# A change to a kernel

A Trainium2 kernel in Tile. Each change is traced through the code before it is run; then its result is given, and at the end why.

## The inputs

From the reference program:

~~~python
D_MODEL = 1024
BATCH = 1
SEQ = 1024
DEPTH = 1
DEC_BATCH = 8
DEC_SEQ = 1
PAST_LEN = 8192
PAGE_SIZE = 128
MIX_W = D_MODEL
POOL_W = MIX_W // 2
RWKV_W = MIX_W - POOL_W
POOL_WINDOWS = (2, 4, 8, 16)
N_POOL_GROUPS = len(POOL_WINDOWS)
POOL_GC = POOL_W // N_POOL_GROUPS
POOL_BUF = max(POOL_WINDOWS) - 1
HEAD_DIM = 64
N_HEADS = RWKV_W // HEAD_DIM
W_LORA = 64
A_LORA = 64
G_LORA = 128
SHIFT_W = 3 * RWKV_W + W_LORA + A_LORA + G_LORA
IN_W = POOL_W + SHIFT_W
D_FF = 4 * D_MODEL
RMS_EPS = 1e-6
GN_EPS = 64e-5
NORM_EPS = 1e-12
kernel_name = 'hymba_pool_rwkv7_decode_step'
_first_inputs = setup_inputs
_narrow_inputs = setup_inputs
~~~

The reference program's inputs, by name, type and shape:

~~~text
x_prompt: float32 [1, 1024, 1024]
x_sample: float32 [8, 1, 1024]
state_wkv: float32 [1, 8, 8, 64, 64]
state_shift: float32 [1, 8, 1, 1792]
state_pool: float32 [1, 8, 15, 512]
norm1_g: float32 [1, 1024]
w_in: float32 [1, 1024, 2304]
shift_mu: float32 [1, 1792]
pool_w: float32 [1, 4, 128, 128]
pool_scale: float32 [1, 512]
w0: float32 [1, 512]
w_lora_up: float32 [1, 64, 512]
a0: float32 [1, 512]
a_lora_up: float32 [1, 64, 512]
g_lora_up: float32 [1, 128, 512]
k_k: float32 [1, 512]
k_a: float32 [1, 512]
r_k: float32 [1, 8, 64]
ln_x_g: float32 [1, 512]
ln_x_b: float32 [1, 512]
w_out: float32 [1, 1024, 1024]
norm2_g: float32 [1, 1024]
w_up: float32 [1, 1024, 4096]
w_down: float32 [1, 4096, 1024]
norm_f_g: float32 [1024]
~~~

## The kernel

This version passes the check below. Parts that the changes do not touch are left out, as marked.

~~~python
from contextlib import ExitStack
import numpy as np
import concourse.bass as bass
from concourse import mybir
F32 = mybir.dt.float32
F32R = mybir.dt.float32r
AF = mybir.ActivationFunctionType
ALU = mybir.AluOpType
AX = mybir.AxisListType
PSUM = bass.MemoryType.PSUM
DRAM = bass.MemoryType.DRAM
P = 128
D = 1024
NP = 1024
NDEC = 8
T = NP + NDEC
BLK = [(0, 512), (512, 260), (772, 260)]
SEG = [(0, 256), (256, 256), (512, 256), (768, 264)]
HALF = [(0, 512), (512, 520)]
KT = D // P
NJ = 14
BIG = 1.0e38
LEAD = 600
LEADX = 300
LEADS = 1000
LEADW = 0
LEADE = 200
LEADI = 500
LEADJ = 500
NMA = 4
NRKV = 2
NWR = 4
NWH = 6
NX = 2
NXT = 8
NUT = 10
NXO = {"11": 2, "t2": 1, "21": 1, "t3": 1, "t1": 1, "22": 1, "t4": 1}
QUEUE = 1
ORDER = """R0 S0 R1 I0 S1 Q C0 R2 S2 I1 C1 R3 S3 I2 P00 P01 T I3 P02 L R4 C2 S4 C3 R5 S5 I4 R6 C4 S6 I5 R7 C5 S7 I6 C6 P10 I7 P11 P12 D"""
NBV = 3
NSEG = 4
V_G1, V_MU, V_PS, V_A0, V_KK, V_KA, V_RK, V_LG, V_LB, V_G2, V_GF, V_W0 = 0, 8, 22, 26, 30, 34, 38, 42, 46, 50, 58, 66
NVEC = 70
C_ID, C_MS, C_BO, C_CJ, C_ON, C_D = 0, 128, 256, 384, 512, 640
C_RC = C_D + 520
NCONST = C_RC + 64
# ... lines 47 to 62 left out
class Unit:
    def __init__(self, hp, half):
        self.hp, self.half = hp, half
        self.nm = f"{hp}_{half}"
        self.AR, self.RB, self.BKT, self.SV, self.bv = {}, {}, {}, {}, {}
def build(nc, tc, I, O, dbg=None):
    with ExitStack() as ctx:
        _build(ctx, nc, tc, I, O, dbg or {})
def _build(ctx, nc, tc, I, O, dbg):
    V, A, PE, SY, GP = nc.vector, nc.scalar, nc.tensor, nc.sync, nc.gpsimd
    def f32(ap):
        return ap.bitcast(F32)
    def act(out, in_, func=AF.Copy, bias=0.0, scale=1.0, **k):
        A.activation(out, in_, func, bias=bias, scale=scale, **k)
    def open_pool(stack, name, bufs=1, **k):
        return stack.enter_context(tc.tile_pool(name=name, bufs=bufs, **k))
    R = (slice(0, 64), slice(64, 128))
    QM = (A, GP, SY)[QUEUE]
# ... lines 81 to 84 left out
    ps_m = open_pool(ctx, "psm", 2, space=PSUM)
    dr = open_pool(ctx, "scratch", space=DRAM)
    mix_d = [[dr.tile([P, HALF[i][1]], F32, name=f"mix{k}_{i}") for i in range(2)] for k in range(KT)]
    cst = cp.tile([P, NCONST], F32, name="cst")
    vec = cp.tile([P, NVEC], F32, name="vec")
    SY.dma_start(vec, I["vecs"])
    ident = cst[:, C_ID:C_ID + 128]
    MS = cst[:, C_MS:C_MS + 128]
    BO = cst[:, C_BO:C_BO + 128]
    CJ = cst[:, C_CJ:C_CJ + 128]
    ON = cst[:, C_ON:C_ON + 128]
    DM = cst[:, C_D:C_D + 520]
    col = lambda base, i: vec[:, base + i:base + i + 1]
    sm = cp.tile([P, 4], F32, name="sm")
# ... lines 99 to 101 left out
    ona = cp.tile([P, 26], F32, name="ona")
    omu, oka, na0, nw0 = ona[:, 0:14], ona[:, 14:18], ona[:, 18:22], ona[:, 22:26]
# ... lines 104 to 106 left out
    V.tensor_scalar(na0, vec[:, V_A0:V_A0 + 4], -1.0, None, ALU.mult)
    def rstd(out, ps, ms, tmp):
        act(ms, ps, AF.Identity, bias=EPS6, scale=1.0 / D)
        act(tmp, ms, AF.Ln)
        act(out, tmp, AF.Exp, scale=-0.5)
        V.tensor_tensor(tmp, out, out, op=ALU.mult)
        V.scalar_tensor_tensor(tmp, tmp, -0.5, ms, ALU.mult, ALU.mult)
        V.scalar_tensor_tensor(out, tmp, 1.5, out, ALU.add, ALU.mult)
    def sigm(out, in_, bias, scale, last_bias=0.0):
        act(out, in_, AF.Exp, bias=bias, scale=scale)
        V.tensor_scalar(out, out, BIG, None, ALU.min)
        act(out, out, AF.Ln, bias=1.0)
        act(out, out, AF.Exp, scale=-1.0, bias=last_bias)
    def weights(src, into=None, q=GP):
        out = []
        n = int(np.prod(src.shape[1:]))
        for o in range(0, n, 512):
            w = min(512, n - o)
            raw = wp.tile([P, 512], F32, tag="wr", name="wr", bufs=NWR)
            if len(src.shape) > 2:
                q.dma_start(raw.rearrange("p (m c) -> p m c", c=P), src)
            else:
                q.dma_start(raw[:, :w], src[:, o:o + w])
            if into:
                h, l = into
            else:
                h = wp.tile([P, 512], F32R, tag="wh", name="wh", bufs=NWH)
                l = wp.tile([P, 512], F32R, tag="wl", name="wl", bufs=NWH)
            with tc.high_priority(offset=LEADW):
                act(h[:, :w], raw[:, :w])
                V.tensor_tensor(l[:, :w], raw[:, :w], f32(h[:, :w]), op=ALU.subtract)
            out += [(h[:, c:c + P], l[:, c:c + P]) for c in range(0, w, P)]
        return out
    def split(raw):
        h = wp.tile([P, 512], F32R, tag="wh", name="wh", bufs=NWH)
        l = wp.tile([P, 512], F32R, tag="wl", name="wl", bufs=NWH)
        act(h, raw)
        V.tensor_tensor(l, raw, f32(h), op=ALU.subtract)
        return h, l
    def gemm(ps, w, ops):
        n = 3 * len(ops)
        i = 0
        for (h, l), (mh, ml) in zip(w, ops):
            for lhs, rhs in ((h, mh), (h, ml), (l, mh)):
                PE.matmul(ps, lhs, rhs, start=i == 0, stop=i == n - 1)
                i += 1
    st_left, st_x, st_s = ExitStack(), ExitStack(), ExitStack()
    zp = open_pool(st_left, "zp", reuse_waits="tile")
    rcp = open_pool(st_left, "rcp", reuse_waits="tile")
    ps_c = open_pool(st_left, "psc", 1, space=PSUM)
    pcs = ps_c.tile([P, 512], F32, name="pcs")
    ps_i = open_pool(st_left, "psi", 1, space=PSUM)
    ps_y = open_pool(st_left, "psy", 2, space=PSUM)
    s1 = open_pool(st_s, "s1", reuse_waits="tile")
    pp = open_pool(st_x, "pp", side="right", reuse_waits="tile")
    xp = open_pool(st_x, "xp", side="right", reuse_waits="tile")
    big = lambda nm, t="u0": pp.tile([P, 536], F32, tag="p" + t, name=nm)
    X = {}
    def token_block(b):
        c0, n = SEG[b]
        xh = xp.tile([P, KT, 264], F32R, tag="xh", name=f"xh{b}", bufs=NX)
        xl = xp.tile([P, KT, 264], F32R, tag="xl", name=f"xl{b}", bufs=NX)
        rs = xp.tile([P, 264], F32, tag="rs", name=f"rs{b}", bufs=NX)
        X[b] = (xh, xl, rs)
        acc = big(f"acc{b}", "f" if b % 2 else "g")[:, :512].rearrange("p (k t) -> p k t", k=2)
        raw = []
        def parts(k):
            if b == 0:
                xr = big(f"xr{b}_{k}", ("u0", "u1", "d0", "d1")[k // 2])
            elif b == 1:
                xr = s1.tile([P, 512 if k > 2 else 520], F32, tag=("w", "a", "t", "kk")[k // 2], name=f"xr{b}_{k}")
            else:
                xr = wp.tile([P, 512], F32, tag="wr", name=f"xr{b}_{k}", bufs=NWR)
            xr = xr[:, :512].rearrange("p (k t) -> p k t", k=2)
            raw.append(xr)
            SY.dma_start(xr, I["xT"][:, k:k + 2, c0:c0 + 256])
            for i in range(2):
                x, g, h = xr[:, i, :], col(V_G1, k + i), xh[:, k + i, :256]
                act(h, x, scale=g)
                V.scalar_tensor_tensor(xl[:, k + i, :256], x, g, f32(h), ALU.mult, ALU.subtract)
        def square(k):
            xr = raw[k // 2]
            if k:
                act(xr, xr, AF.Square)
                V.tensor_tensor(acc, acc, xr, op=ALU.add)
            else:
                act(acc, xr, AF.Square)
        for k in range(0, KT, 2):
            parts(k)
            if b > 1:
                square(k)
            if b == 0 and k == 2:
                yield
        yield
        if b < 2:
            for k in range(0, KT, 2):
                square(k)
        ss = (ps_i if b < 2 else ps_d).tile([P, 512], F32, tag="i" if b < 2 else "d", name=f"ss{b}")
        for i in range(2):
            PE.matmul(ss[:, :256], ON, acc[:, i, :], start=i == 0, stop=i == 1)
        if b == 3:
            xd, xg = (s1.tile([P, KT, NDEC], F32, tag=x, name=f"xd{x}") for x in ("t", "kk"))
            SY.dma_start(xd, I["xT"][:, :, NP:])
            V.tensor_tensor(xg, xd, vec[:, V_G1:V_G1 + 8].unsqueeze(2).to_broadcast([P, KT, NDEC]), op=ALU.mult)
            act(xh[:, :, 256:264], xg)
            V.tensor_tensor(xl[:, :, 256:264], xg, f32(xh[:, :, 256:264]), op=ALU.subtract)
            V.tensor_tensor(xg, xd, xd, op=ALU.mult)
            V.tensor_reduce(xd[:, 0, :], xg.rearrange("p k b -> p b k"), axis=AX.X, op=ALU.add)
            PE.matmul(ss[:, 256:264], ON, xd[:, 0, :], start=True, stop=True)
        ms, t = (s1.tile([P, 264], F32, tag="pr", name=f"{x}{b}", bufs=3) for x in ("ms", "tt"))
        with tc.high_priority(offset=LEADX if b > 1 else 0):
            rstd(rs[:, :n], ss[:, :n], ms[:, :n], t[:, :n])
        yield
    def project_block(m, w, b, use):
        n = SEG[b][1]
        first = m == 17 and b < 2
        ps = (ps_y if first else ps_d).tile([P, 512], F32, tag="y" if first else "d", name=f"pj{m}_{b}")
        gemm(ps[:, :n], w, [(X[b][0][:, k, :n], X[b][1][:, k, :n]) for k in range(KT)])
        with tc.high_priority(offset=LEADE):
            use(b, n, ps, X[b][2])
    ahead, late = {}, {}
    def project(m, half, use):
        w = ahead.pop(m, None) or weights(I["w_in"][m])
        for b in (2 * half, 2 * half + 1):
            if b in late:
                with tc.high_priority(offset=LEADX):
                    next(late.pop(b))
            project_block(m, w, b, use)
    tailU = zp.tile([P, 4, 23], F32, name="tailU")
    tailS = zp.tile([P, NJ, 9], F32, name="tailS")
    prevT = zp.tile([P, NJ, NDEC], F32, name="prevT")
    carry = zp.tile([P, NJ], F32, name="carry")
    def shifted(j, half, out):
        mu = col(V_MU, j)
        def use(b, n, ps, rs):
            l0 = 256 * (b % 2)
            pr = s1.tile([P, 264], F32, tag="pr", name=f"pr{j}_{b}", bufs=3)
            V.tensor_tensor(pr[:, :n], ps[:, :n], rs[:, :n], op=ALU.mult)
            act(out[:, l0:l0 + n], pr[:, :n], scale=omu[:, j:j + 1])
            d = out[:, l0 + 1:l0 + 256]
            V.scalar_tensor_tensor(d, pr[:, 0:255], mu, d, ALU.mult, ALU.add)
            if b:
                d = out[:, l0:l0 + 1]
                V.scalar_tensor_tensor(d, carry[:, j:j + 1], mu, d, ALU.mult, ALU.add)
            if b < 3:
                act(carry[:, j:j + 1], pr[:, 255:256])
            else:
                d = out[:, l0 + 256:l0 + 264]
                V.scalar_tensor_tensor(d, prevT[:, j, :], mu, d, ALU.mult, ALU.add)
                act(tailS[:, j, :], pr[:, 255:264])
        project(4 + j, half, use)
    wup, aup, lol = (zp.tile([P, 512], F32R, name=x) for x in ("wup", "aup", "lol"))
    glu = zp.tile([P, 512], F32, name="glu")
    Zt = {}
    def low_rank(half):
        n = HALF[half][1]
        z0 = big(f"z0{half}", "f")
        zw, za = (zp.tile([P, 520], F32R, tag=x, name=f"{x}{half}") for x in ("zw", "za"))
        z1 = zp.tile([P, 520], F32, tag="z1", name=f"z1{half}", bufs=2)
        shifted(12, half, z0)
        shifted(13, half, z1)
        sigm(z0[0:64, :n], z0[0:64, :n], 0.0, 2.0)
# ... lines 269 to 274 left out
    def lora_up(ps, w, hp, z, r, cs):
        hcol = slice(hp * P, (hp + 1) * P)
        PE.matmul(ps, w[:, hcol], z[:, cs], start=True, stop=False)
        PE.matmul(ps, lol[r, hcol], z[r, cs], start=False, stop=True)
    dvec = zp.tile([P, 4, 5, NDEC], F32, name="dvec")
    rocol = zp.tile([P, 4, NDEC], F32, name="rocol")
    def rkv(U):
        U.k, U.r, U.v = (s1.tile([P, 520], F32, tag=x, name=f"{x}{U.nm}", bufs=NRKV) for x in "krv")
        for t, base in ((U.k, 4), (U.r, 0), (U.v, 8)):
            shifted(base + U.hp, U.half, t)
    Sf = [zp.tile([P, 64], F32, name=f"Sf{hp}") for hp in range(4)]
    def stage1(U):
        hp, nm = U.hp, U.nm
        zw, za, _ = Zt[U.half]
        U.gam = rcp.tile([P, 8], F32, tag="gam", name=f"gam{nm}", bufs=4)
        U.AA = rcp.tile([P, 8 * 64 + 16], F32, tag="AA", name=f"AA{nm}", bufs=2)
# ... lines 291 to 293 left out
        tmp = lambda x, w=512: s1.tile([P, w], F32, tag=x, name=f"{x}{nm}")
        psm = lambda x: ps_m.tile([P, 512], F32, tag="m", name=f"{x}{nm}")
# ... lines 296 to 309 left out
        t, kk = tmp("t"), tmp("kk")
        act(t, k, AF.Square, scale=col(V_KK, hp))
        pk = psm("pk")
        PE.matmul(pk, BO, t, start=True, stop=True)
        act(t, pk, AF.Ln, bias=EPS12)
        act(t, t, AF.Exp, scale=-0.5)
# ... lines 316 to 319 left out
        U.bv = rcp.tile([P, 512], F32, tag="bv", name=f"bv{nm}", bufs=NBV)
        V.scalar_tensor_tensor(U.bv, r, col(V_RK, hp), k, ALU.mult, ALU.mult)
        pb = psm("pb")
        PE.matmul(pb, BO, U.bv, start=True, stop=True)
        V.tensor_tensor(U.bv, pb, v, op=ALU.mult)
        act(a, w, AF.Exp)
        act(w, w, AF.Exp, scale=-1.0)
        Ep, Em = (x.rearrange("p (c t) -> p c t", t=65) for x in (w, a))
        act(U.gam, Ep[:, :, 64])
        for i in range(2):
# ... lines 330 to 333 left out
            AR, RB = U.AR[i], U.RB[i] = ARs[seg], RBs[seg]
# ... lines 335 to 340 left out
            for h in range(2):
                rr, ro = R[h], R[1 - h]
                psc = ps_m.tile([P, 4, 128], F32, tag="m", name=f"sc{nm}_{h}")
# ... lines 344 to 351 left out
            BKT = U.BKT[i] = rcp.tile([P, 4, 2, 64], F32, tag="BKT", name=f"BKT{nm}", bufs=NSEG)
            SV = U.SV[i] = rcp.tile([P, 4, 2, 64], F32, tag="SV", name=f"SV{nm}", bufs=NSEG)
            for h in range(2):
                rr = R[h]
                pt = ps_m.tile([P, 4, 128], F32, tag="m", name=f"bkt{nm}_{h}")
# ... lines 357 to 359 left out
            pv = ps_m.tile([P, 2, 128], F32, tag="m", name=f"vt{nm}")
# ... lines 361 to 366 left out
    ARs = [rcp.tile([P, 4, 2, 2, 64], F32, name=f"AR{i}") for i in range(NSEG)]
    RBs = [rcp.tile([P, 4, 2, 64], F32, name=f"RB{i}") for i in range(NSEG)]
    BK = rcp.tile([P, 4, 4, 64], F32, name="BK")
# ... lines 370 to 372 left out
    Xs = rcp.tile([64, 272], F32, name="Xs")
    Es = rcp.tile([64, 16, 48], F32, name="Es")
    TTs = [rcp.tile([P, 8, 2, 64], F32, name=f"TT{i}") for i in range(2)]
    blk_d = [dr.tile([32 * 2080], F32, name=f"blk{i}") for i in range(2)]
    inv_d = [dr.tile([8, 4, 32, 64], F32, name=f"inv{i}") for i in range(2)]
    parity = [0]
    def inverse_setup():
        V.memset(Xs, 0.0)
        for t in range(16):
            V.memset(Xs[:, 17 * t:17 * t + 1], 1.0)
        V.memset(Es, 0.0)
        for t in TTs:
            V.memset(t, 0.0)
        for d in inv_d:
            SY.dma_start(d[:, :, 16:32, 32:64].rearrange("c g i k -> (c g) i k"), Es[0:32, :, 0:32])
    def inverse(U):
        i2 = parity[0]
        parity[0] = 1 - i2
        blk, inv, TT = blk_d[i2], inv_d[i2], TTs[i2]
        AA = U.AA[:, 0:512].rearrange("p (c t) -> p c t", t=64)
        Dg = rcp.tile([64, 272], F32, tag="Dg", name=f"Dg{U.nm}")
        tm = rcp.tile([64, 512], F32, tag="tm", name=f"tm{U.nm}")
        tw = rcp.tile([64, 64], F32, tag="tw", name=f"tw{U.nm}")
# ... lines 396 to 401 left out
        with tc.high_priority(offset=LEADI):
            m = 1
            while m < 16:
                nb = 8 // m
                def quarter(x, r, c):
                    o = 16 * m * r + m * c
                    x = x.rearrange("p (b q) -> p b q", b=nb)[:, :, o:o + 16 * m]
                    return x.rearrange("p b (i c) -> p b i c", c=16)[:, :, :, 0:m]
# ... lines 410 to 412 left out
                else:
                    W = tw[:, :8 * m].rearrange("p (b i j) -> p b i j", b=nb, i=m)
# ... lines 415 to 430 left out
            X = Xs[:, 0:256].rearrange("p (t s) -> p t s", s=16)
            XT = X.rearrange("p t s -> p s t")
            act(Es[0:32, :, 0:16], XT[0:32])
            act(Es[32:64, :, 16:32], XT[32:64])
            act(Es[0:32, :, 32:48], X[0:32])
            act(Es[32:64, :, 32:48], XT[32:64])
            fl = lambda x: x.rearrange("c g i k -> (c g) i k")
            SY.dma_start(fl(inv[:, :, 0:16, 0:48]), Es[0:32])
            SY.dma_start(fl(inv[:, :, 16:32, 0:32]), Es[32:64, :, 0:32])
            SY.dma_start(fl(inv[:, :, 0:16, 48:64]), Es[32:64, :, 32:48])
            TX = rcp.tile([P, 8, 64], F32, tag="TX", name=f"TX{U.nm}")
            SY.dma_start(TX, inv.rearrange("c g r k -> (g r) c k"))
        with tc.high_priority(offset=LEADJ):
            pi = ps_i.tile([P, 512], F32, tag="i", name=f"pi{U.nm}")
# ... lines 445 to 451 left out
            Z = rcp.tile([P, 8, 16], F32, tag="Z", name=f"Z{U.nm}")
# ... lines 453 to 460 left out
            XB = rcp.tile([P, 8, 32], F32, tag="Dg", name=f"XB{U.nm}")
            V.transpose(XB, TX[:, :, 0:32])
            Z2 = rcp.tile([P, 8, 32], F32, tag="tm", name=f"Z2{U.nm}")
            RQ = [(slice(64 * h, 64 * h + 32), slice(64 * h + 32, 64 * h + 64)) for h in range(2)]
# ... lines 465 to 478 left out
    def chain(U):
        hp = U.hp
        z1 = Zt[U.half][2]
        for i in range(2):
            nm = f"{hp}_{2 * U.half + i}"
            AR, RB, BKT, SV, TT = U.AR[i], U.RB[i], U.BKT[i], U.SV[i], U.TT
# ... lines 485 to 490 left out
            pyp = ps_y.tile([P, 512], F32, tag="y", name=f"py{nm}")
            py = pyp.rearrange("p (c h t) -> p c h t", h=2, t=64)
            for c in range(4):
                g = 4 * i + c
                gn = f"{U.nm}_{g}"
                sg = rcp.tile([P, 2, 64], F32, tag="sg", name=f"sg{gn}", bufs=2)
# ... lines 497 to 502 left out
                Q = rcp.tile([P, 2, 64], F32, tag="Q", name=f"Q{gn}", bufs=2)
# ... lines 504 to 517 left out
            ys = rcp.tile([P, 256], F32, tag="ys", name=f"ys{nm}", bufs=2)
# ... lines 519 to 524 left out
    def post(hp, nm, ps, ys, n, bv, zg, out):
        pm, pv = ps[:, 256:512], ps[:, 0:256]
        PE.matmul(pm[:, :n], CJ, ys, start=True, stop=True)
        q = rcp.tile([P, 256], F32, tag="q", name=f"q{nm}", bufs=1)
# ... lines 529 to 537 left out
    def decode(dp):
# ... lines 539 to 542 left out
        da, dq, dk, dw, dy = (dp.tile([P, 4, 8], F32, tag=x, name=x) for x in ("da", "dq", "dk", "dw", "dy"))
        r2 = dp.tile([P, 4, 8, 2], F32, tag="r2", name="r2")
        i2 = dp.tile([P, 64], F32, tag="i2", name="i2")
        kk, b1, k, r, v = (dvec[:, :, q, :] for q in range(5))
        fl = lambda x: x.rearrange("p g b -> p (g b)")
        V.tensor_tensor(i2, ident[:, 0:64], ident[:, 64:128], op=ALU.add)
        V.memset(r2, 0.0)
        S = []
        for hp in range(4):
            S.append(dp.tile([P, 8, 64], F32, tag="S", name=f"dS{hp}", bufs=2))
            SY.dma_start(S[hp], I["state_wkvT"][:, hp])
        pt, pw = (ps_m.tile([P, 512], F32, tag="m", name=x) for x in ("pad", "pwd"))
# ... lines 555 to 559 left out
        V.tensor_tensor(da, o4(0), v4(V_A0), op=ALU.add)
# ... lines 561 to 563 left out
        act(dw, dw, AF.Exp, scale=-1.0)
        V.tensor_tensor(dk, k, v4(V_KK), op=ALU.mult)
        V.tensor_tensor(dq, dk, dk, op=ALU.mult)
        PE.matmul(pt[:, 64:96], BO, fl(dq), start=True, stop=True)
        act(dq, o4(64), AF.Ln, bias=EPS12)
        act(dq, dq, AF.Exp, scale=-0.5)
        V.tensor_tensor(kk, dk, dq, op=ALU.mult)
        V.tensor_tensor(b1, kk, da, op=ALU.mult)
        V.tensor_tensor(da, da, v4(V_KA), op=ALU.mult)
        V.tensor_tensor(da, da, bc4(oka), op=ALU.add)
        V.tensor_tensor(k, k, da, op=ALU.mult)
        V.tensor_tensor(dq, r, k, op=ALU.mult)
        V.tensor_tensor(dq, dq, v4(V_RK), op=ALU.mult)
        PE.matmul(pt[:, 128:160], BO, fl(dq), start=True, stop=True)
        V.tensor_tensor(rocol, o4(128), v, op=ALU.mult)
# ... lines 579 to 581 left out
        for hp in range(4):
            q5 = lambda q: dvec[:, hp, q, :]
            W, X2, T2 = (dp.tile([P, 8, 64], F32, tag=x, name=f"{x}{hp}") for x in ("dW", "dX", "dT"))
            pa, pv = (ps_m.tile([P, 512], F32, tag="m", name=f"{x}{hp}") for x in ("dpa", "dpv"))
# ... lines 586 to 604 left out
        pt = ps_m.tile([P, 512], F32, tag="m", name="ydT")
# ... lines 606 to 612 left out
        act(dq, dq, AF.Exp, scale=-0.5)
        V.tensor_tensor(da, o4(64), dq, op=ALU.mult)
        V.tensor_tensor(da, da, v4(V_LG), op=ALU.mult)
        V.tensor_tensor(da, da, rocol, op=ALU.add)
        V.tensor_tensor(da, da, v4(V_LB), op=ALU.add)
        V.tensor_tensor(da, da, o4(192), op=ALU.mult)
        for hp in range(4):
            SY.dma_start(mix_d[4 + hp][1][:, 512:520], da[:, hp, :])
    poold = zp.tile([P, 4, NDEC], F32, name="poold")
    ucar = zp.tile([P, 4, 16], F32, name="ucar")
    def pool_rows():
        sp = big("sp")
        SY.dma_start(sp[:, :480], I["state_poolT"])
        for g, win in enumerate((2, 4, 8, 16)):
            V.tensor_reduce(poold[:, g, :], sp[:, 120 * g:120 * g + 120].rearrange("p (b r) -> p b r", r=15)[:, :, 16 - win:15],
                            axis=AX.X, op=ALU.add)
        QM.dma_start(O["pool_s"], I["state_pool"][:, 1:15, :])
    def pool_group(g, half):
# ... lines 631 to 635 left out
        else:
            GP.memset(u[:, 0:16], 0.0)
        def use(b, n, ps, rs):
            l0 = 16 + 256 * (b % 2)
            V.tensor_tensor(u[:, l0:l0 + n], ps[:, :n], rs[:, :n], op=ALU.mult)
# ... lines 641 to 645 left out
        pw_sb = pp.tile([P, P], F32, tag="pw", name=f"pw{g}_{half}")
# ... lines 647 to 667 left out
        for o, w in ((0, 256), (256, n - 256)):
            ps = ps_m.tile([P, 512], F32, tag="m", name=f"po{g}_{half}_{o}")
# ... lines 670 to 673 left out
    def pools(half, part):
        if part == 0:
            groups[half] = [pool_group(g, half) for g in range(4)]
        for g in ((0, 1, 0, 1, 0, 1), (2, 3, 2, 3, 0, 1, 2, 3), (2, 3))[part]:
            next(groups[half][g], None)
    def tails():
        QM.dma_start(O["tailU"], tailU)
        QM.dma_start(O["tailS"], tailS)
    units = [Unit(n % 4, n // 4) for n in range(8)]
    starts = [token_block(b) for b in range(2)]
    ahead[16] = weights(I["w_in"][16, :, 0:512])
# ... lines 685 to 688 left out
    ahead[17] = weights(I["w_in"][17])
# ... lines 690 to 693 left out
    for w, r, src in ((wup, R[0], "w_lora_up"), (aup, R[1], "a_lora_up")):
        raw = wp.tile([P, 512], F32, tag="wr", name=f"r{src}", bufs=NWR)
# ... lines 696 to 698 left out
        V.tensor_tensor(lol[r], raw[r], f32(w[r]), op=ALU.subtract)
# ... lines 700 to 702 left out
    def lead_chain(U):
        with tc.high_priority(offset=LEAD):
            chain(U)
    def later_tokens():
        with tc.high_priority(offset=LEADX):
            late.update((b, token_block(b)) for b in (2, 3))
            next(late[2])
            ahead[16] = weights(I["w_in"][16])
            next(late[3])
    st_d = ExitStack()
    dec = []
    def decode_start():
        st_s.close()
        dec.append(decode(open_pool(st_d, "dp", reuse_waits="tile")))
        next(dec[0])
    calls = {"R": rkv, "S": stage1, "I": inverse, "C": lead_chain}
# ... lines 719 to 729 left out
    def open_x1(half):
        c0, n = HALF[half]
        xq = open_pool(ctx, f"x1{half}", side="right", reuse_waits="tile")
        x1.append(xq.tile([P, KT, n], F32, name=f"x1{half}"))
        for k in range(0, KT, 4):
            SY.dma_start(x1[half][:, k:k + 4, :], I["xT"][:, k:k + 4, c0:c0 + n])
    def x1s(m, c, n):
        h = int(c >= 512)
        return x1[h][:, m, c - 512 * h:c - 512 * h + n]
    def mixed(op, k, half, bufs):
        n = HALF[half][1]
        raw = op.tile([P, n], F32, tag="mr", name=f"mr{k}_{half}", bufs=bufs)
        h = op.tile([P, n], F32R, tag="mh", name=f"mh{k}_{half}", bufs=8)
        l = op.tile([P, n], F32R, tag="ml", name=f"ml{k}_{half}", bufs=8)
        SY.dma_start(raw, mix_d[k][half])
        act(h, raw)
        V.tensor_tensor(l, raw, f32(h), op=ALU.subtract)
        return h, l
    def out_block(m, w, ops, half, o, q):
        c = HALF[half][0] + o
        ps = ps_d.tile([P, 512], F32, tag="d", name=f"mx{half}_{m}_{o}_{len(ops)}")
        gemm(ps[:, :q], w, [(h[:, o:o + q], l[:, o:o + q]) for h, l in ops])
        d = x1s(m, c, q)
        V.tensor_tensor(d, ps[:, :q], d, op=ALU.add)
    lead_chain(units[7])
    open_x1(0)
    with tc.tile_pool(name="opa", bufs=1, side="right", reuse_waits="tile") as op:
        ops = [mixed(op, k, 0, NMA) for k in range(KT)]
        for m in range(KT):
# ... lines 759 to 761 left out
    for _ in dec:
        pass
    st_d.close()
    st_left.close()
    hq = open_pool(ctx, "h2", reuse_waits="tile")
    KIND = ("11", "t2", "21", "t3", "t1", "22", "t4")
    XO = [{}, {}]
    rs2 = hq.tile([P, T], F32, name="rs2")
    xtmp = lambda x, n: hq.tile([P, 260], F32, tag="xt", name=x, bufs=NXT)[:, :n]
    def norm2(c, n, tmp):
        ss = ps_m.tile([P, 512], F32, tag="m", name=f"ss2{c}")
        acc = tmp(f"acc2{c}")[:, :n]
        for m in range(KT):
            sq = tmp(f"sq2_{c}_{m}")[:, :n] if m else acc
            act(sq, x1s(m, c, n), AF.Square)
            if m:
                V.tensor_tensor(acc, acc, sq, op=ALU.add)
        PE.matmul(ss[:, :n], ON, acc, start=True, stop=True)
        rstd(rs2[:, c:c + n], ss[:, :n], tmp(f"ms2{c}")[:, :n], tmp(f"tt2{c}")[:, :n])
    def up_operands(half):
        c0, n = HALF[half]
        q = n // 2
        for i in KIND:
            XO[half][i] = [hq.tile([P, 4, 260], F32R, tag=f"x{i}{x}", name=f"x{i}{x}{half}", bufs=NXO[i]) for x in "hl"]
        def put(i, k, x):
            h, l = (t[:, k, :q] for t in XO[half][i])
            act(h, x)
            V.tensor_tensor(l, x, f32(h), op=ALU.subtract)
        for k in range(4):
            b = {}
            for i, (kk, o) in {"11": (k, c0), "12": (k, c0 + q), "22": (k + 4, c0 + q), "21": (k + 4, c0)}.items():
                b[i] = xtmp(f"b{i}_{k}_{half}", q)
                V.scalar_tensor_tensor(b[i], x1s(kk, o, q), col(V_G2, kk), rs2[:, o:o + q], ALU.mult, ALU.mult)
            for out, x, y in (("t1", "12", "11"), ("t2", "22", "t1"), ("t3", "22", "12"), ("t4", "21", "t2")):
                b[out] = b["12"] if out == "t3" else xtmp(f"{out}_{k}_{half}", q)
                V.tensor_tensor(b[out], b[x], b[y], op=ALU.subtract)
            for i in KIND:
                put(i, k, b[i])
    ups = {}
    def up_pair(p):
        half, f0 = p // 16, 2 * (p % 16)
        q = HALF[half][1] // 2
        X = XO[half]
        for f in (0, 1):
            ups[2 * p + f] = [mp.tile([P, 520], F32R, tag=f"u{x}", name=f"u{x}{2 * p + f}", bufs=6) for x in "hl"]
        a = {}
        for k in range(2):
            for f in range(2):
                i = f"{f + 1}{k + 1}"
                a[i] = mp.tile([P, 512], F32, tag=f"a{i}", name=f"a{i}_{p}")
                SY.dma_start(a[i], I["w_up"][f0 + f][:, 512 * k:512 * k + 512])
        for out, x, y, op in (("s3", "11", "21", ALU.subtract), ("s1", "21", "22", ALU.add), ("s2", "s1", "11", ALU.subtract),
                              ("s4", "12", "s2", ALU.subtract)):
            a[out] = mp.tile([P, 512], F32, tag=f"a{out}", name=f"a{out}_{p}")
            GP.tensor_tensor(a[out], a[x], a[y], op=op)
        tmp = lambda x: mp.tile([P, 260], F32, tag="u", name=f"{x}_{p}", bufs=NUT)[:, :q]
        banks = iter(range(7))
        def product(s, x):
            i = next(banks)
            ps = (ps_u if i % 3 else ps_m).tile([P, 512], F32, tag="u" if i % 3 else "m", name=f"b{i}_{p}")[:, :q]
            h, l = split(a[s])
            for k in range(4):
                c = slice(P * k, P * k + P)
                xh, xl = (t[:, k, :q] for t in X[x])
                for i, (lhs, rhs) in enumerate(((h, xh), (h, xl), (l, xh))):
                    PE.matmul(ps, lhs[:, c], rhs, start=k == i == 0, stop=k == 3 and i == 2)
            return ps
        def emit(f, j, c):
            cs = slice(j * q, j * q + q)
            uh, ul = (t[:, cs] for t in ups[2 * p + f])
            u = tmp(f"u{f}{j}")
            act(c, c, AF.Relu)
            act(u, c, AF.Square)
            act(uh, u)
            V.tensor_tensor(ul, u, f32(uh), op=ALU.subtract)
        def plus(x, s, ps):
            t = tmp(x)
            V.tensor_tensor(t, s, ps, op=ALU.add)
            return t
        ps = product("11", "11")
        p1 = tmp("p1")
        act(p1, ps)
        u2 = plus("u2", p1, product("s2", "t2"))
        emit(0, 0, plus("c11", p1, product("12", "21")))
        u3 = plus("u3", u2, product("s3", "t3"))
        ps = product("s1", "t1")
        u4 = plus("u4", u2, ps)
        emit(1, 1, plus("c22", u3, ps))
        emit(1, 0, plus("c21", u3, product("22", "t4")))
        emit(0, 1, plus("c12", u4, product("s4", "22")))
    ps_u = open_pool(ctx, "psu", 4, space=PSUM)
    with tc.tile_pool(name="opb", bufs=1, reuse_waits="tile") as op:
        ops = [mixed(op, k, 1, 3) for k in range(KT - 1)]
        for m in range(KT):
# ... lines 856 to 858 left out
        norm2(0, 512, lambda x: op.tile([P, 512], F32, tag="n2", name=x, bufs=2))
        up_operands(0)
        last = [mixed(op, KT - 1, 1, 3)]
        w7 = [w for m in (0, 4) for w in weights(I["w_out"][m:m + 4, :, (KT - 1) * P:].rearrange("m p c -> p m c"))]
        for m in range(KT):
            for o in (0, 260):
                out_block(m, w7[m:m + 1], last, 1, o, 260)
    mp = open_pool(ctx, "mlp", reuse_waits="tile")
    tmp = lambda x, t="u": mp.tile([P, 512], F32, tag="v" + t, name=x, bufs=2 if t == "u" else 1)
    MB = [[BLK[0]], BLK[1:]]
    def down(g, m, blk, w):
        c, n = blk
        half = int(c > 0)
        o = c - 512 * half
        ps = ps_d.tile([P, 512], F32, tag="d", name=f"dn{g}_{m}_{c}")
        gemm(ps[:, :n], w, [tuple(t[:, o:o + n] for t in ups[32 * half + 4 * g + j]) for j in range(4)])
        d = x1s(m, c, n)
        V.tensor_tensor(d, ps[:, :n], d, op=ALU.add)
    def final(b, m, rs):
        c, n = BLK[b]
        h = int(b > 0)
        d = x1s(m, c, n)
        V.scalar_tensor_tensor(d, d, col(V_GF, m), rs, ALU.mult, ALU.mult)
        k = 2 if b == 2 else 4
        if m % k == k - 1:
            o = c - 512 * h
            (A if m == 3 else SY).dma_start(O["yT"][:, m + 1 - k:m + 1, c:c + n], x1[h][:, m + 1 - k:m + 1, o:o + n])
    def final_scale(b, ss):
        c, n = BLK[b]
        rs = mp.tile([P, 512], F32, tag="rs3", name=f"rs3{b}", bufs=2)[:, :n]
        rstd(rs, ss[:, :n], tmp(f"ms3{b}")[:, :n], tmp(f"tt3{b}")[:, :n])
        return [(b, m, rs) for m in range(KT)]
# ... lines 891 to 894 left out
    for G in range(15):
        half, g = G // 8, G % 8
        if G != 7:
            up_pair(2 * G + 2)
        else:
            up_operands(1)
        for m in range(KT):
# ... lines 902 to 904 left out
        if G == 7:
            up_pair(2 * G + 2)
        up_pair(2 * G + 3)
        if G == 7:
            c, n = BLK[0]
            ss = ps_m.tile([P, 512], F32, tag="m", name="ss30")
            acc = tmp("acc30", "acc")
            for m in range(KT):
                sq = tmp(f"sq3_0_{m}") if m else acc
                act(sq, x1s(m, c, n), AF.Square)
                if m:
                    V.tensor_tensor(acc, acc, sq, op=ALU.add)
            PE.matmul(ss, ON, acc, start=True, stop=True)
            for x in final_scale(0, ss):
                final(*x)
    w7 = [[hq.tile([P, 4, 260], F32R, tag=f"x{i}{x}", name=f"w7{i}{x}", bufs=NXO[i]).rearrange("p k t -> p (k t)")[:, :512]
           for x in "hl"] for i in KIND[:4]]
    ws = [weights(I["w_down"][7, m], None if m < 4 else w7[m - 4], q=SY) for m in range(KT)]
    pending = []
    for b in (1, 2):
        c, n = BLK[b]
        ss = ps_u.tile([P, 512], F32, tag="u", name=f"ss3{b}")
        acc = tmp(f"acc3{c}", "acc")[:, :n]
# ... lines 928 to 942 left out
        pending += final_scale(b, ss)
    for q in pending:
        final(*q)
OUTS = {
# ... lines 947 to 949 left out
def layout(inp):
# ... lines 951 to 953 left out
    A = {}
# ... lines 955 to 959 left out
    A["w_in"] = tiles(g("w_in")[0]).reshape(18, P, D)
# ... lines 961 to 972 left out
def program(A, dbg=()):
    import concourse.bacc as bacc
    import concourse.tile as tile
    nc = bacc.Bacc("TRN2", target_bir_lowering=False, num_devices=1)
    I = {n: nc.dram_tensor(f"in_{n}", a.shape, F32, kind="ExternalInput").ap() for n, a in A.items()}
    O = {n: nc.dram_tensor(f"out_{n}", s, F32, kind="ExternalOutput").ap() for n, s in OUTS.items()}
    G = {n: nc.dram_tensor(f"dbg_{n}", s, F32, kind="ExternalOutput").ap() for n, s in dbg}
    with tile.TileContext(nc) as tc:
        build(nc, tc, I, O, G)
    return nc
def kernel(**inputs):
    from concourse.bass_utils import run_bass_kernel_spmd as run
    A = layout(inputs)
    nc = program(A)
    r = run(nc, [{f"in_{n}": a for n, a in A.items()}], core_ids=[0]).results[0]
    return outputs({n: r[f"out_{n}"] for n in OUTS})
def outputs(o):
    y = o["yT"].transpose(2, 1, 0).reshape(T, D)
    rows = lambda t: t.transpose(2, 1, 0).reshape(t.shape[2], -1)
    shift, pool = rows(o["tailS"]), rows(o["tailU"])
    return (
        y[:NP].reshape(1, NP, D), y[NP:].reshape(NDEC, 1, D),
        o["wkv_p"].reshape(1, 1, 8, 64, 64).transpose(0, 1, 2, 4, 3),
        shift[0].reshape(1, 1, 1, NJ * P), pool[:15].reshape(1, 1, 15, 512),
        o["wkv_s"].reshape(2, 64, 4, NDEC, 64).transpose(3, 2, 0, 4, 1).reshape(1, NDEC, 8, 64, 64), shift[1:].reshape(1, 8, 1, NJ * P),
        np.concatenate([o["pool_s"], pool[15:, None]], axis=1)[None],
    )
~~~

## The check

Each version is built for the chip and then run in the instruction-level simulator with its race detector on. The run must end, and the outputs must be finite and agree with the reference within bounds. A version can fail by a data race, a semaphore race, a deadlock, NaN or inf, wrong values, a read of memory that it has not written, or a refusal by the build. The simulator fills memory that was never written with NaN and refuses most reads of bytes that still belong to an earlier tile. Tile gives a tile its slot at its first write; tiles of one tag take their slots in the order in which the code first writes them, while other ready work may be reordered; a deadlock over slots is found when the kernel is built.

## Change 1, to the kernel above

~~~diff
--- before.py
+++ after.py
@@ -34,7 +34,6 @@
 NX = 2
 NXT = 8
 NUT = 10
-NXO = {"11": 2, "t2": 1, "21": 1, "t3": 1, "t1": 1, "22": 1, "t4": 1}
 QUEUE = 1
 ORDER = """R0 S0 R1 I0 S1 Q C0 R2 S2 I1 C1 R3 S3 I2 P00 P01 T I3 P02 L R4 C2 S4 C3 R5 S5 I4 R6 C4 S6 I5 R7 C5 S7 I6 C6 P10 I7 P11 P12 D"""
 NBV = 3
@@ -164,10 +163,13 @@
     X = {}
     def token_block(b):
         c0, n = SEG[b]
-        xh = xp.tile([P, KT, 264], F32R, tag="xh", name=f"xh{b}", bufs=NX)
-        xl = xp.tile([P, KT, 264], F32R, tag="xl", name=f"xl{b}", bufs=NX)
-        rs = xp.tile([P, 264], F32, tag="rs", name=f"rs{b}", bufs=NX)
+        xh = xp.tile([P, KT, 266], F32R, tag="xh", name=f"xh{b}", bufs=NX)
+        xl = xp.tile([P, KT, 266], F32R, tag="xl", name=f"xl{b}", bufs=NX)
+        rs = xp.tile([P, 266], F32, tag="rs", name=f"rs{b}", bufs=NX)
         X[b] = (xh, xl, rs)
+        if b:
+            for t, q in zip(X[b][:2], X[b - 1]):
+                act(t[:, :, 0:2], f32(q[:, :, 256:258]))
         acc = big(f"acc{b}", "f" if b % 2 else "g")[:, :512].rearrange("p (k t) -> p k t", k=2)
         raw = []
         def parts(k):
@@ -181,9 +183,9 @@
             raw.append(xr)
             SY.dma_start(xr, I["xT"][:, k:k + 2, c0:c0 + 256])
             for i in range(2):
-                x, g, h = xr[:, i, :], col(V_G1, k + i), xh[:, k + i, :256]
+                x, g, h = xr[:, i, :], col(V_G1, k + i), xh[:, k + i, 2:258]
                 act(h, x, scale=g)
-                V.scalar_tensor_tensor(xl[:, k + i, :256], x, g, f32(h), ALU.mult, ALU.subtract)
+                V.scalar_tensor_tensor(xl[:, k + i, 2:258], x, g, f32(h), ALU.mult, ALU.subtract)
         def square(k):
             xr = raw[k // 2]
             if k:
@@ -208,52 +210,61 @@
             xd, xg = (s1.tile([P, KT, NDEC], F32, tag=x, name=f"xd{x}") for x in ("t", "kk"))
             SY.dma_start(xd, I["xT"][:, :, NP:])
             V.tensor_tensor(xg, xd, vec[:, V_G1:V_G1 + 8].unsqueeze(2).to_broadcast([P, KT, NDEC]), op=ALU.mult)
-            act(xh[:, :, 256:264], xg)
-            V.tensor_tensor(xl[:, :, 256:264], xg, f32(xh[:, :, 256:264]), op=ALU.subtract)
+            act(xh[:, :, 258:266], xg)
+            V.tensor_tensor(xl[:, :, 258:266], xg, f32(xh[:, :, 258:266]), op=ALU.subtract)
             V.tensor_tensor(xg, xd, xd, op=ALU.mult)
             V.tensor_reduce(xd[:, 0, :], xg.rearrange("p k b -> p b k"), axis=AX.X, op=ALU.add)
             PE.matmul(ss[:, 256:264], ON, xd[:, 0, :], start=True, stop=True)
         ms, t = (s1.tile([P, 264], F32, tag="pr", name=f"{x}{b}", bufs=3) for x in ("ms", "tt"))
-        with tc.high_priority(offset=LEADX if b > 1 else 0):
-            rstd(rs[:, :n], ss[:, :n], ms[:, :n], t[:, :n])
+        with tc.high_priority(offset=LEADX if b == 2 else 0):
+            rstd(rs[:, 2:n + 2], ss[:, :n], ms[:, :n], t[:, :n])
+            if b:
+                act(rs[:, 0:2], X[b - 1][2][:, 256:258])
         yield
-    def project_block(m, w, b, use):
-        n = SEG[b][1]
+    def project_block(m, w, b, use, o=2):
+        n = SEG[b][1] + 2 - o
         first = m == 17 and b < 2
         ps = (ps_y if first else ps_d).tile([P, 512], F32, tag="y" if first else "d", name=f"pj{m}_{b}")
-        gemm(ps[:, :n], w, [(X[b][0][:, k, :n], X[b][1][:, k, :n]) for k in range(KT)])
+        gemm(ps[:, :n], w, [(X[b][0][:, k, o:o + n], X[b][1][:, k, o:o + n]) for k in range(KT)])
         with tc.high_priority(offset=LEADE):
-            use(b, n, ps, X[b][2])
+            use(b, n, ps, X[b][2][:, o:])
     ahead, late = {}, {}
+    def project_later():
+        ws = [ahead.pop(m) for m in (16, 17)]
+        for b in (2, 3):
+            next(late.pop(b))
+            if b == 2:
+                next(late[3])
+            for w, (m, use) in zip(ws, hold):
+                project_block(m, w, b, use, 0)
+    hold = []
     def project(m, half, use):
+        if m > 15 and half:
+            hold.append((m, use))
+            return
         w = ahead.pop(m, None) or weights(I["w_in"][m])
         for b in (2 * half, 2 * half + 1):
             if b in late:
                 with tc.high_priority(offset=LEADX):
                     next(late.pop(b))
-            project_block(m, w, b, use)
+            project_block(m, w, b, use, 0 if b else 2)
     tailU = zp.tile([P, 4, 23], F32, name="tailU")
     tailS = zp.tile([P, NJ, 9], F32, name="tailS")
     prevT = zp.tile([P, NJ, NDEC], F32, name="prevT")
-    carry = zp.tile([P, NJ], F32, name="carry")
     def shifted(j, half, out):
         mu = col(V_MU, j)
         def use(b, n, ps, rs):
             l0 = 256 * (b % 2)
-            pr = s1.tile([P, 264], F32, tag="pr", name=f"pr{j}_{b}", bufs=3)
-            V.tensor_tensor(pr[:, :n], ps[:, :n], rs[:, :n], op=ALU.mult)
-            act(out[:, l0:l0 + n], pr[:, :n], scale=omu[:, j:j + 1])
-            d = out[:, l0 + 1:l0 + 256]
-            V.scalar_tensor_tensor(d, pr[:, 0:255], mu, d, ALU.mult, ALU.add)
-            if b:
-                d = out[:, l0:l0 + 1]
-                V.scalar_tensor_tensor(d, carry[:, j:j + 1], mu, d, ALU.mult, ALU.add)
-            if b < 3:
-                act(carry[:, j:j + 1], pr[:, 255:256])
-            else:
+            f = 0 if b else 2
+            pr = s1.tile([P, 266], F32, tag="pr", name=f"pr{j}_{b}", bufs=3)
+            V.tensor_tensor(pr[:, f:f + n], ps[:, :n], rs[:, :n], op=ALU.mult)
+            act(out[:, l0:l0 + SEG[b][1]], pr[:, 2:f + n], scale=omu[:, j:j + 1])
+            d = out[:, l0 + f // 2:l0 + 256]
+            V.scalar_tensor_tensor(d, pr[:, 1 + f // 2:257], mu, d, ALU.mult, ALU.add)
+            if b == 3:
                 d = out[:, l0 + 256:l0 + 264]
                 V.scalar_tensor_tensor(d, prevT[:, j, :], mu, d, ALU.mult, ALU.add)
-                act(tailS[:, j, :], pr[:, 255:264])
+                act(tailS[:, j, :], pr[:, 257:266])
         project(4 + j, half, use)
     wup, aup, lol = (zp.tile([P, 512], F32R, name=x) for x in ("wup", "aup", "lol"))
     glu = zp.tile([P, 512], F32, name="glu")
@@ -265,6 +276,8 @@
         z1 = zp.tile([P, 520], F32, tag="z1", name=f"z1{half}", bufs=2)
         shifted(12, half, z0)
         shifted(13, half, z1)
+        if half:
+            project_later()
         sigm(z0[0:64, :n], z0[0:64, :n], 0.0, 2.0)
         V.tensor_scalar(z0[0:64, :n], z0[0:64, :n], -2.0, 1.0, ALU.mult, ALU.add)
         for z, r, q in ((zw, R[0], R[1]), (za, R[1], R[0])):
@@ -371,7 +384,7 @@
     for t in (*ARs, *RBs, BK):
         GP.memset(t, 0.0)
     Xs = rcp.tile([64, 272], F32, name="Xs")
-    Es = rcp.tile([64, 16, 48], F32, name="Es")
+    Es = rcp.tile([64, 16, 32], F32, name="Es")
     TTs = [rcp.tile([P, 8, 2, 64], F32, name=f"TT{i}") for i in range(2)]
     blk_d = [dr.tile([32 * 2080], F32, name=f"blk{i}") for i in range(2)]
     inv_d = [dr.tile([8, 4, 32, 64], F32, name=f"inv{i}") for i in range(2)]
@@ -384,7 +397,8 @@
         for t in TTs:
             V.memset(t, 0.0)
         for d in inv_d:
-            SY.dma_start(d[:, :, 16:32, 32:64].rearrange("c g i k -> (c g) i k"), Es[0:32, :, 0:32])
+            for x in (d[:, :, 16:32, 0:32], d[:, :, 16:32, 32:64], d[:, :, 0:16, 16:48]):
+                SY.dma_start(x.rearrange("c g i k -> (c g) i k"), Es[0:32])
     def inverse(U):
         i2 = parity[0]
         parity[0] = 1 - i2
@@ -430,14 +444,13 @@
                 m *= 2
             X = Xs[:, 0:256].rearrange("p (t s) -> p t s", s=16)
             XT = X.rearrange("p t s -> p s t")
-            act(Es[0:32, :, 0:16], XT[0:32])
-            act(Es[32:64, :, 16:32], XT[32:64])
-            act(Es[0:32, :, 32:48], X[0:32])
-            act(Es[32:64, :, 32:48], XT[32:64])
+            act(Es[:, :, 0:16], XT)
+            act(Es[0:32, :, 16:32], X[0:32])
             fl = lambda x: x.rearrange("c g i k -> (c g) i k")
-            SY.dma_start(fl(inv[:, :, 0:16, 0:48]), Es[0:32])
-            SY.dma_start(fl(inv[:, :, 16:32, 0:32]), Es[32:64, :, 0:32])
-            SY.dma_start(fl(inv[:, :, 0:16, 48:64]), Es[32:64, :, 32:48])
+            SY.dma_start(fl(inv[:, :, 0:16, 0:16]), Es[0:32, :, 0:16])
+            SY.dma_start(fl(inv[:, :, 0:16, 32:48]), Es[0:32, :, 16:32])
+            SY.dma_start(fl(inv[:, :, 16:32, 16:32]), Es[32:64, :, 0:16])
+            SY.dma_start(fl(inv[:, :, 0:16, 48:64]), Es[32:64, :, 0:16])
             TX = rcp.tile([P, 8, 64], F32, tag="TX", name=f"TX{U.nm}")
             SY.dma_start(TX, inv.rearrange("c g r k -> (g r) c k"))
         with tc.high_priority(offset=LEADJ):
@@ -708,7 +721,7 @@
             late.update((b, token_block(b)) for b in (2, 3))
             next(late[2])
             ahead[16] = weights(I["w_in"][16])
-            next(late[3])
+            ahead[17] = weights(I["w_in"][17])
     st_d = ExitStack()
     dec = []
     def decode_start():
@@ -728,9 +741,11 @@
     st_x.close()
     x1 = []
     def open_x1(half):
-        c0, n = HALF[half]
+        n = HALF[half][1]
         xq = open_pool(ctx, f"x1{half}", side="right", reuse_waits="tile")
         x1.append(xq.tile([P, KT, n], F32, name=f"x1{half}"))
+    def load_x1(half):
+        c0, n = HALF[half]
         for k in range(0, KT, 4):
             SY.dma_start(x1[half][:, k:k + 4, :], I["xT"][:, k:k + 4, c0:c0 + n])
     def x1s(m, c, n):
@@ -755,6 +770,7 @@
     open_x1(0)
     with tc.tile_pool(name="opa", bufs=1, side="right", reuse_waits="tile") as op:
         ops = [mixed(op, k, 0, NMA) for k in range(KT)]
+        load_x1(0)
         for m in range(KT):
             out_block(m, weights(I["w_out"][m]), ops, 0, 0, 512)
             next(dec, None)
@@ -782,23 +798,32 @@
         c0, n = HALF[half]
         q = n // 2
         for i in KIND:
-            XO[half][i] = [hq.tile([P, 4, 260], F32R, tag=f"x{i}{x}", name=f"x{i}{x}{half}", bufs=NXO[i]) for x in "hl"]
+            XO[half][i] = [hq.tile([P, 4, 260], F32R, tag=f"x{i}{x}", name=f"x{i}{x}{half}") for x in "hl"]
         def put(i, k, x):
             h, l = (t[:, k, :q] for t in XO[half][i])
             act(h, x)
             V.tensor_tensor(l, x, f32(h), op=ALU.subtract)
         for k in range(4):
             b = {}
-            for i, (kk, o) in {"11": (k, c0), "12": (k, c0 + q), "22": (k + 4, c0 + q), "21": (k + 4, c0)}.items():
+            def normed(i, kk, o):
                 b[i] = xtmp(f"b{i}_{k}_{half}", q)
                 V.scalar_tensor_tensor(b[i], x1s(kk, o, q), col(V_G2, kk), rs2[:, o:o + q], ALU.mult, ALU.mult)
-            for out, x, y in (("t1", "12", "11"), ("t2", "22", "t1"), ("t3", "22", "12"), ("t4", "21", "t2")):
-                b[out] = b["12"] if out == "t3" else xtmp(f"{out}_{k}_{half}", q)
+            def less(i, x, y, out):
                 V.tensor_tensor(b[out], b[x], b[y], op=ALU.subtract)
-            for i in KIND:
-                put(i, k, b[i])
+                put(i, k, b[out])
+            normed("11", k, c0)
+            put("11", k, b["11"])
+            normed("21", k + 4, c0)
+            put("21", k, b["21"])
+            normed("12", k, c0 + q)
+            less("t1", "12", "11", "11")
+            normed("22", k + 4, c0 + q)
+            put("22", k, b["22"])
+            less("t2", "22", "11", "11")
+            less("t3", "22", "12", "12")
+            less("t4", "21", "11", "21")
     ups = {}
-    def up_pair(p):
+    def up_pair(p, between=()):
         half, f0 = p // 16, 2 * (p % 16)
         q = HALF[half][1] // 2
         X = XO[half]
@@ -813,7 +838,7 @@
         for out, x, y, op in (("s3", "11", "21", ALU.subtract), ("s1", "21", "22", ALU.add), ("s2", "s1", "11", ALU.subtract),
                               ("s4", "12", "s2", ALU.subtract)):
             a[out] = mp.tile([P, 512], F32, tag=f"a{out}", name=f"a{out}_{p}")
-            GP.tensor_tensor(a[out], a[x], a[y], op=op)
+            V.tensor_tensor(a[out], a[x], a[y], op=op)
         tmp = lambda x: mp.tile([P, 260], F32, tag="u", name=f"{x}_{p}", bufs=NUT)[:, :q]
         banks = iter(range(7))
         def product(s, x):
@@ -838,12 +863,17 @@
             t = tmp(x)
             V.tensor_tensor(t, s, ps, op=ALU.add)
             return t
+        between = iter(between)
         ps = product("11", "11")
         p1 = tmp("p1")
         act(p1, ps)
+        next(between, None)
+        emit(0, 0, plus("c11", p1, product("12", "21")))
+        next(between, None)
         u2 = plus("u2", p1, product("s2", "t2"))
-        emit(0, 0, plus("c11", p1, product("12", "21")))
+        next(between, None)
         u3 = plus("u3", u2, product("s3", "t3"))
+        next(between, None)
         ps = product("s1", "t1")
         u4 = plus("u4", u2, ps)
         emit(1, 1, plus("c22", u3, ps))
@@ -852,19 +882,20 @@
     ps_u = open_pool(ctx, "psu", 4, space=PSUM)
     with tc.tile_pool(name="opb", bufs=1, reuse_waits="tile") as op:
         ops = [mixed(op, k, 1, 3) for k in range(KT - 1)]
+        load_x1(1)
+        norm2(0, 512, lambda x: op.tile([P, 512], F32, tag="n2", name=x, bufs=2))
+        up_operands(0)
         for m in range(KT):
             w = weights(I["w_out"][m, :, :(KT - 1) * P])
             for o in (0, 260):
                 out_block(m, w, ops, 1, o, 260)
-        norm2(0, 512, lambda x: op.tile([P, 512], F32, tag="n2", name=x, bufs=2))
-        up_operands(0)
         last = [mixed(op, KT - 1, 1, 3)]
         w7 = [w for m in (0, 4) for w in weights(I["w_out"][m:m + 4, :, (KT - 1) * P:].rearrange("m p c -> p m c"))]
         for m in range(KT):
             for o in (0, 260):
                 out_block(m, w7[m:m + 1], last, 1, o, 260)
     mp = open_pool(ctx, "mlp", reuse_waits="tile")
-    tmp = lambda x, t="u": mp.tile([P, 512], F32, tag="v" + t, name=x, bufs=2 if t == "u" else 1)
+    tmp = lambda x, t="u": mp.tile([P, 260], F32, tag="v" + t, name=x, bufs=2 if t == "u" else 1)
     MB = [[BLK[0]], BLK[1:]]
     def down(g, m, blk, w):
         c, n = blk
@@ -874,50 +905,52 @@
         gemm(ps[:, :n], w, [tuple(t[:, o:o + n] for t in ups[32 * half + 4 * g + j]) for j in range(4)])
         d = x1s(m, c, n)
         V.tensor_tensor(d, ps[:, :n], d, op=ALU.add)
-    def final(b, m, rs):
-        c, n = BLK[b]
-        h = int(b > 0)
+    def final(blk, m, rs):
+        c, n = blk
+        h = int(c >= 512)
         d = x1s(m, c, n)
         V.scalar_tensor_tensor(d, d, col(V_GF, m), rs, ALU.mult, ALU.mult)
-        k = 2 if b == 2 else 4
+        k = 2 if c == 772 else 4
         if m % k == k - 1:
             o = c - 512 * h
             (A if m == 3 else SY).dma_start(O["yT"][:, m + 1 - k:m + 1, c:c + n], x1[h][:, m + 1 - k:m + 1, o:o + n])
-    def final_scale(b, ss):
-        c, n = BLK[b]
-        rs = mp.tile([P, 512], F32, tag="rs3", name=f"rs3{b}", bufs=2)[:, :n]
-        rstd(rs, ss[:, :n], tmp(f"ms3{b}")[:, :n], tmp(f"tt3{b}")[:, :n])
-        return [(b, m, rs) for m in range(KT)]
+    def final_scale(blk, ss):
+        c, n = blk
+        rs = mp.tile([P, 260], F32, tag="rs3", name=f"rs3{c}", bufs=2)[:, :n]
+        rstd(rs, ss[:, :n], tmp(f"ms3{c}")[:, :n], tmp(f"tt3{c}")[:, :n])
+        return [(blk, m, rs) for m in range(KT)]
     up_pair(0)
     for c, n in BLK[1:]:
         norm2(c, n, tmp)
     up_pair(1)
-    for G in range(15):
+    def downs(G, ms):
         half, g = G // 8, G % 8
-        if G != 7:
-            up_pair(2 * G + 2)
-        else:
-            up_operands(1)
-        for m in range(KT):
+        for m in ms:
             w = weights(I["w_down"][g, m], q=SY)
             for blk in MB[half]:
                 down(g, m, blk, w)
+            yield
+    for G in range(15):
+        first, rest = downs(G, range(4)), downs(G, range(4, 8))
         if G == 7:
-            up_pair(2 * G + 2)
-        up_pair(2 * G + 3)
+            up_operands(1)
+            for _ in first:
+                pass
+        up_pair(2 * G + 2, rest if G == 7 else first)
+        up_pair(2 * G + 3, () if G == 7 else rest)
         if G == 7:
-            c, n = BLK[0]
-            ss = ps_m.tile([P, 512], F32, tag="m", name="ss30")
-            acc = tmp("acc30", "acc")
-            for m in range(KT):
-                sq = tmp(f"sq3_0_{m}") if m else acc
-                act(sq, x1s(m, c, n), AF.Square)
-                if m:
-                    V.tensor_tensor(acc, acc, sq, op=ALU.add)
-            PE.matmul(ss, ON, acc, start=True, stop=True)
-            for x in final_scale(0, ss):
-                final(*x)
-    w7 = [[hq.tile([P, 4, 260], F32R, tag=f"x{i}{x}", name=f"w7{i}{x}", bufs=NXO[i]).rearrange("p k t -> p (k t)")[:, :512]
+            for c in (0, 256):
+                ss = ps_m.tile([P, 512], F32, tag="m", name=f"ss30{c}")[:, :256]
+                acc = tmp(f"acc30{c}", "acc")[:, :256]
+                for m in range(KT):
+                    sq = tmp(f"sq3_{c}_{m}")[:, :256] if m else acc
+                    act(sq, x1s(m, c, 256), AF.Square)
+                    if m:
+                        V.tensor_tensor(acc, acc, sq, op=ALU.add)
+                PE.matmul(ss, ON, acc, start=True, stop=True)
+                for x in final_scale((c, 256), ss):
+                    final(*x)
+    w7 = [[hq.tile([P, 4, 260], F32R, tag=f"x{i}{x}", name=f"w7{i}{x}").rearrange("p k t -> p (k t)")[:, :512]
            for x in "hl"] for i in KIND[:4]]
     ws = [weights(I["w_down"][7, m], None if m < 4 else w7[m - 4], q=SY) for m in range(KT)]
     pending = []
@@ -940,7 +973,7 @@
             for q in pending:
                 final(*q)
             pending = []
-        pending += final_scale(b, ss)
+        pending += final_scale(BLK[b], ss)
     for q in pending:
         final(*q)
 OUTS = {
~~~

### Trace

1. Hunks in order.
 - `NXO` goes; its users take the pool default.
 - Tokens: `xh`, `xl`, `rs` widen 264 to 266; columns 0:2 hold a halo of the previous block; data start at 2.
 - `project_block` gains `o`; `project_later` and `hold` appear; `shifted` loses `carry`; `low_rank` calls `project_later`.
 - `Es` shrinks to [64,16,32]; the zeroing and the four `inv` DMAs change.
 - `later_tokens` loads weights 17 instead of advancing `late[3]`.
 - `open_x1` splits off `load_x1`.
 - `up_operands` works in place; `up_pair` takes `between`; four GP `tensor_tensor` operations move to V.
 - `norm2(0)` and `up_operands(0)` move up; `tmp` narrows to 260; `final`/`final_scale` take a block; `downs` interleaves.

2. Halo contents. Block b-1 holds token i at column 2+i, so 256:258 are its tokens 254 and 255. `act(t[:, :, 0:2], f32(q[:, :, 256:258]))` puts them at 0:2, with an F32R output written by ACT. Blocks 2 and 3 run through `late`, in order, so their sources are written. For block 1 the calls on `starts` are partly left out; block 0 yields once after k=2, so the order of those calls matters. It cannot be read here.

3. `rs`. `rstd(rs[:, 2:n + 2], ...)` writes 2:258, or 2:266 for b=3. `act(rs[:, 0:2], X[b - 1][2][:, 256:258])` completes it. With `o=0`, `use` gets rs[0:258] (b=3: 0:266): all written. With `o=2` and b=0 it gets 2:258. The halo is never read for block 0.

4. Shapes in `shifted`.
 - b=0: f=2, n=256. `pr[:, 2:258]` is written, out 0:256 reads 2:258, and d = out[1:256] reads pr[2:257], 255 wide on both sides.
 - b=1: f=0, n=258. out 256:512 reads pr[2:258]; d is 256 wide and reads pr[1:257], whose first column is token 255 of block 0, the former `carry`.
 - b=3: n=266. out 256:520 reads pr[2:266]; `tailS` reads 257:266, nine columns. 266 fp32 fit one 512-column bank. All match.

5. Does the pool's `use` receive 258 columns? It writes `u[:, l0:l0 + n]` from `ps[:, :n]` with no offset; with `o=0` and b=1 it would land two tokens late. `project` passes `0 if b else 2`, and `project_later` passes 0, so the default `o=2` serves a direct caller of `project_block`. With that default n is 256 (264 for b=3) and the pool lines fit unchanged. The call inside `pool_group` is left out, so this stays a risk rather than a finding.

6. Slots of `xh`, `xl`, `rs`, NX=2. Block 2 takes block 0's, block 3 takes block 1's. Block 1's last readers are the token-2 halo copies, and the `rs` one is made in `next(late.pop(2))`, traced before `next(late[3])`. No reader of block 1 comes after block 3's first write.

7. `acc3` and `z01` share tag `pf`, one slot. `acc3` is written at `next(late[3])`, then `z01` by `project_block(16, b=2)`, while the `ss3` matmul that frees `acc3` is traced later. Is that a cycle? The write of `z01` waits for `ss3`. `ss3` needs a `d` bank; only an earlier projection's `pr` multiply must free one. `pr` has three slots: `ms2` and `tt2` retire after `rstd`, `pr12_2` and `pr13_2` take two, and neither multiply touches `z01`. PE has nothing queued that needs `z01`. So `ss3` can be issued first and frees the slot. The order closes.

8. Weights at T. `ahead[16]` and `ahead[17]` hold 4 of 6 `wh`/`wl` slots. Tokens 2 and 3 use `wr` only, each square following its part, so slots turn over. `project_later` pops both weights before any new ones; `hold` carries m 16 and 17 in that order; `late` is empty before R4.

9. `inverse`. Zeros now cover rows 16:32 whole and rows 0:16, columns 16:48, all from `Es[0:32]`, [32,16,32], equal in shape to each target. Per unit: 0:16 gets XT low, 32:48 gets X low, rows 16:32 columns 16:32 get XT high, 48:64 XT high. Columns 16:32 of rows 0:16 and 0:16 of rows 16:32 stay zero, as the old `Es` zeros gave. The setup now overlaps later writes in DRAM, and `inv_d` are pool tiles, so the write order and the `Es` read-before-write are tracked dependencies.

10. `load_x1`. `x1[0]` is written after the mixed loads and before the first `out_block`. `x1[1]` is appended by a call to `open_x1(1)` not printed; its load precedes the half-1 `out_block`. `norm2(0)` reads half 0 only, complete by the end of `opa`.

11. `up_operands` in place. b11 becomes 12-11 = t1, is put, then 22-t1 = t2, is put; b12 becomes 22-12 = t3; b21 becomes 21-t2 = t4, with 21 already put. The values equal the old ones. Four `xt` tiles per k against 8 slots. The single slot of x11 is safe: pair 15, the last half-0 reader, is traced at G=6, before `up_operands(1)`.

12. `up_pair` with `between`. Each list of four m is drained by the four `next` calls. `ups` tags have 6 slots: group G holds 4, pair 2G+2 holds 2. Pair 2G+3 first writes `uh` in `emit(0, 0)` after m=4 only, while m=5..7 still read group G. Does this lock? Only `act(uh, u)` and the `ul` subtract wait; `u` occupies one of 10. Downs 5 to 7 need `wr`, `wh`, `ps_d`, and products s2, s3 need `ps_u`, `ps_m`; none needs `uh`. They run, group G retires, and `uh` gets a slot before `emit(1, 1)`. For G=7 rest runs inside pair 16, the same way.

13. Banks. c11 now takes product 1 and s2 product 2, both `ps_u`; the bank counter still yields seven. V replaces GP on SBUF fp32 inputs, legal for that engine; the Trainium skill says Vector inputs should start in one quadrant, and all start at partition 0.

14. Finals. Blocks (0,256) and (256,256) fit the 260-wide `tmp` and `rs3`; h = 0, o = c, and output slices 0:4 and 4:8 cover both halves. Blocks 512 and 772 have n=260. `final_scale(BLK[b], ss)` passes the tuple that `final` unpacks.

15. Space: xh, xl add 256 bytes, rs 64, pr 96; `Es` gives back 1024, so the token stage shrinks. Later pools lose the second x11 pair.

16. Weighing. No certain fault is printed. The riskiest new access is the halo read of block 1 and the pool's `n`; for the latter the `o=2` default closes it in design. The riskiest slot wait is `uh` in step 12, closed by downs not reading it. A pass is forecast, with wrong values or an unwritten read as the remaining risks in unseen lines.

Verdict before the run: it passes the check (chance of passing: 73 in 100).

### Result

The version passed the check.

## Why change 1 passed

A near version read memory that it had not written, or went out of bounds:

~~~text
RuntimeError: Attempt to read data for sbuf tensor x11_7047 (id: 817) accessed memory that's potentially conflicting with
  - ml0_0_6516 (line 758, 
~~~

From that version to this one:

~~~diff
--- before.py
+++ after.py
@@ -883,4 +883,5 @@
     with tc.tile_pool(name="opb", bufs=1, reuse_waits="tile") as op:
         ops = [mixed(op, k, 1, 3) for k in range(KT - 1)]
+        load_x1(1)
         norm2(0, 512, lambda x: op.tile([P, 512], F32, tag="n2", name=x, bufs=2))
         up_operands(0)
~~~

The split of `open_x1` is the place that could break most easily. Before the change, one function both allocated `x1[half]` and loaded it from `I["xT"]`. Afterwards `open_x1` only allocates, so each half needs its own `load_x1` before `out_block` runs `V.tensor_tensor(d, ps[:, :n], d, op=ALU.add)` (with `:q` there), which reads `d` as the residual.

`load_x1(0)` covers half 0. `load_x1(1)`, after the `mixed(op, k, 1, 3)` loads and before the half-1 `out_block` loop, covers half 1.

The near version differs only by lacking `load_x1(1)`. The tile in its message, `x11`, is `x1[1]` by the name `f"x1{half}"`; the up operands of that kind are named `x11h0`, `x11l0`, `x11h1` and `x11l1`. The other tile, `ml0_0`, is the `l` tile of `mixed(op, 0, 0, NMA)` in the right-side pool `opa`. With no load, `x11` was read while its bytes still counted as that tile's. The first reader is likely the half-1 `out_block` add, since the message names no instruction.

The rule, given by the check's description and shown by the message, is that most reads of bytes that still belong to an earlier tile are refused. In the kernel before the change the load inside `open_x1` protected these lines.

On a chip. No chip run of this version is shown, and a pass in the simulator leaves that open.

The trace in hindsight. The forecast was right. Step 10 decided it: "its load precedes the half-1 `out_block`" is the line the near version lacks. Step 16 nevertheless ranked the halo read and the `uh` wait above it.

Step 12 is false in "G=7 rest runs inside pair 16, the same way". Group 7 is pairs 14 and 15, holding 4 of 6 slots, and pair 16 takes the other 2 once group 6 retires, so it does not wait on group 7's later downs. Pair 17 comes after `rest` is drained.

Steps 2 and 5 rested on left-out lines: the calls on `starts`, and the pool's projection call. Step 10 also rested on an unprinted `open_x1(1)`. The pass settles these for the simulator only; the slot questions of steps 7 and 12 were settled when the kernel was built, since a deadlock over slots is found there.

To carry over. When a change splits a function that allocates and loads a tile, check that every instance, here each half, gets its load before the first read, including in-place adds that read the destination.
